# A change to a kernel

A Trainium2 kernel in Tile. Each change is traced through the code before it is run; then its result is given, and at the end why.

## The inputs

From the reference program:

~~~python
D_MODEL = 1024
BATCH = 1
SEQ = 256
DEPTH = 4
GRID_W = 64
CTX_LEN = 256
N_MIXERS = 3
N_A = (DEPTH + 2) // 3
N_B = (DEPTH + 1) // 3
N_C = DEPTH // 3
N_MOD = 6
SSD_EXPAND = 2
D_INNER = SSD_EXPAND * D_MODEL
SSD_HEADDIM = 64
SSD_HEADS = D_INNER // SSD_HEADDIM
SSD_GROUPS = 4
SSD_HPG = SSD_HEADS // SSD_GROUPS
SSD_STATE = 128
SSD_CONV_W = 5
SSD_CHUNK = 128
SSD_CONV_DIM = D_INNER + 2 * SSD_GROUPS * SSD_STATE
SSD_IN_DIM = D_INNER + SSD_CONV_DIM + 2 * SSD_HEADS
ATTN_HEAD_DIM = 64
ATTN_Q_HEADS = D_MODEL // ATTN_HEAD_DIM
ATTN_KV_HEADS = 4
ATTN_GROUP = ATTN_Q_HEADS // ATTN_KV_HEADS
ATTN_WINDOW = 128
ATTN_BLOCK = 128
ATTN_BAND = ATTN_BLOCK + 2 * ATTN_WINDOW
ATTN_QKV_DIM = (ATTN_Q_HEADS + 2 * ATTN_KV_HEADS) * ATTN_HEAD_DIM
ROPE_BASE = 10000.0
ROPE_FREQS = ATTN_HEAD_DIM // 4
GMLP_WIDTH = 2 * D_MODEL
GMLP_GROUPS = 8
GMLP_GROUP_DIM = GMLP_WIDTH // GMLP_GROUPS
GMLP_CHUNK = 128
FFN_HIDDEN = -(-8 * D_MODEL // (3 * 256)) * 256
~~~

The reference program's inputs, by name, type and shape:

~~~text
x: float32 [1, 256, 1024]
c: float32 [1, 1024]
ctx: float32 [1, 256, 1024]
c_ctx: float32 [1024]
w_mod: float32 [4, 1024, 6144]
b_mod: float32 [4, 6144]
norm_g: float32 [4, 2, 1024]
final_g: float32 [1024]
ssd_w_in: float32 [2, 1024, 5184]
ssd_conv_w: float32 [2, 5, 3072]
ssd_conv_b: float32 [2, 3072]
ssd_a_log: float32 [2, 2, 32]
ssd_dt_bias: float32 [2, 2, 32]
ssd_d: float32 [2, 32]
ssd_norm_w: float32 [2, 2048]
ssd_w_out: float32 [2, 2048, 1024]
attn_w_qkv: float32 [1, 1024, 1536]
attn_sink: float32 [1, 16]
attn_w_o: float32 [1, 1024, 1024]
gmlp_w_in: float32 [1, 1024, 4096]
gmlp_ln_g: float32 [1, 2048]
gmlp_ln_b: float32 [1, 2048]
gmlp_w_s: float32 [1, 8, 128, 128]
gmlp_b_s: float32 [1, 8, 128]
gmlp_w_out: float32 [1, 2048, 1024]
ffn_w_in: float32 [4, 1024, 5632]
ffn_w_out: float32 [4, 2816, 1024]
~~~

## The kernel

This version passes the check below. Parts that the changes do not touch are left out, as marked.

~~~python
from contextlib import ExitStack
import numpy as np
import concourse.bass as bass
import concourse.tile as tile
from concourse import mybir
from concourse._compat import with_exitstack
F32 = mybir.dt.float32
F32R = mybir.dt.float32r
BF16 = mybir.dt.bfloat16
I32 = mybir.dt.int32
AF = mybir.ActivationFunctionType
ALU = mybir.AluOpType
AX = mybir.AxisListType
PSUM = bass.MemoryType.PSUM
P = 128
D = 1024
KD = D // P
T = 512
HT = 256
DEPTH = 4
DI = 2048
NH = 32
FH = 2816
NF = FH // P
FPARTS = (8, 7, 7)
CTX, LAT = 0, 1
NEG = -3.0e38
LOG1P_TERMS = 8
DT_LEAST = 1.0e-37
RAW_BUFS = 3
PIECE = 512
NORM_LEAD = 1000
POOL_ROWS = 1
SG_BUFS = 2
SS_BUFS = {"E": 2, "W": 4, "xw": 3, "yt": 3, "st": 5, "bt": 2, "ct": 3, "xt": 3, "bm": 1, "cu": 1, "cl": 1}
SS_TURN = (
# ... lines 37 to 39 left out
SS_OUT = ((0, 0), (0, 1), (1, 0), (1, 1)) + tuple((hv, m) for m in range(2, 8) for hv in range(2))
EARLY = 2
MOD_RATE = 3
OUT_POOL = 1
MOD_EARLY = 2
GQP = (0, 1)
XWA = tuple((d, c) for d in range(2) for c in range(4))
XWP = ((), ((1, 3),))
XGP = (0, 0)
WEP = ((), ())
LOP = (1, 1)
SHARE = ((0, 5), (0, 6), (0, 7))
SHARE_LO = 1
YT_MM = 0
YP_LATE = 0
YT_COPY = 1
SLOTS = ((2,) * 9 + (1,) * 4 + (2, 1, 1), (4, 4, 4, 4, 2, 2, 2, 2))
TSP = ((), ())
QF_BUFS = 7
P4_BUFS = 4
SOFT_AHEAD = 3
SC_MM = (3,)
SC_FROM = 4
SPLIT_BUFS = 4
TAIL_POOL = (5, 7)
C_BMOD = 0
C_NG = C_BMOD + DEPTH * 48
C_FG = C_NG + DEPTH * 16
C_CW = C_FG + 8
C_CB = C_CW + 2 * 5 * 24
C_NW = C_CB + 2 * 24
C_LG = C_NW + 2 * 16
C_LB = C_LG + 16
C_CV = C_LB + 16
C_DTB = C_CV + 16
NPAR = C_DTB + 2
PAD = 16
K_ID, K_ONE = 0, 128
NK0 = 256
K_LE, K_GE, K_GT, K_LT = 256, 384, 512, 640
# ... lines 80 to 82 left out
K_SG, K_CM = 1664, 2304
NKALL = 2560
def half(h):
    return slice(h * HT, (h + 1) * HT)
class Builder:
    def __init__(self, ctx, tc, ap):
        self.ctx, self.tc, self.nc, self.ap = ctx, tc, tc.nc, ap
        nc = self.nc
        pool = lambda name, bufs=1, **kw: ctx.enter_context(tc.tile_pool(name=name, bufs=bufs, **kw))
        self.cp = pool("cp")
        self.sp = pool("sp", 2)
        self.wp = pool("wp")
# ... lines 95 to 99 left out
        self.par = cp.tile([P, NPAR + PAD], F32, name="par")[:, :NPAR]
        nc.sync.dma_start(self.par, ap["pars"])
        self.k0 = cp.tile([P, NK0], F32, name="k0")
# ... lines 103 to 105 left out
        self.h = [cp.tile([P, KD, HT], F32, name=f"h{i}") for i in range(2)]
# ... lines 107 to 110 left out
        self.a_hi = self.a_lo = None
        self.acc, self.sqlast = {}, None
        self.plan = []
        self.ready = {}
        self.emitted = 0
        self.ahead = 2
        self.lo_eng = nc.vector
        self.lo_alt = None
    def chunk(self, src, n, narrow=False):
        self.plan.append((src, n, bool(narrow)))
        return len(self.plan) - 1
    def load(self, src, n):
        raw = self.wp.tile([P, 1024], F32, tag="raw", name="raw", bufs=RAW_BUFS)
        self.nc.sync.dma_start(raw[:, :n], src)
        return raw
    def pump(self, upto):
        nc = self.nc
        while self.emitted < min(upto + 1, len(self.plan)):
# ... lines 129 to 132 left out
            hi, lo = (
                self.wp.tile([P, 1088], F32R, tag=f"{nm}{i}", name=f"{nm}{i}", bufs=1)[:, s : s + 1024]
# ... lines 135 to 143 left out
    def get(self, idx):
        self.pump(idx + self.ahead)
        return self.ready.pop(idx)
    def mm3(self, out, wh, wl, xh, xl, first, last):
        nc = self.nc
        nc.tensor.matmul(out, wh, xh, start=first, stop=False)
        nc.tensor.matmul(out, wh, xl, start=False, stop=False)
        self.last_mm = nc.tensor.matmul(out, wl, xh, start=False, stop=last).ins
# ... lines 152 to 170 left out
    def product(self, w, ks, rhs, mcols, t0, t1, epi):
        hi, lo = w
        acc = self.pm.tile([P, 512], F32, tag="mm", name="mm")
        o = acc[:mcols, : t1 - t0]
        for j, k in enumerate(ks):
            xh, xl = rhs(k, slice(t0, t1))
            sl = slice(j * mcols, (j + 1) * mcols)
            self.mm3(o, hi[:, sl], lo[:, sl], xh, xl, j == 0, j == len(ks) - 1)
        epi(t0, t1, o)
    def rhs_a(self, k, sl):
        return self.a_hi[:, k, sl], self.a_lo[:, k, sl]
    def split(self, hi, lo, src, scale=None):
        nc = self.nc
        if scale is None:
            nc.scalar.copy(hi, src)
            nc.vector.tensor_tensor(out=lo, in0=src, in1=hi.bitcast(F32), op=ALU.subtract)
        else:
            nc.scalar.activation(hi, src, AF.Identity, scale=scale)
            nc.vector.scalar_tensor_tensor(lo, src, scale, hi.bitcast(F32), ALU.mult, ALU.subtract)
    def rsqrt(self, v, n, mul, add, root=None):
        nc, sp = self.nc, self.sp
        x = sp.tile([P, 8], F32, tag="rq_x", name="rq_x")[:, :n]
        nc.vector.tensor_scalar(x, v, mul, add, ALU.mult, ALU.add)
        y = sp.tile([P, 8], F32, tag="rq_y", name="rq_y")[:, :n]
        t = sp.tile([P, 8], F32, tag="rq_t", name="rq_t")[:, :n]
# ... lines 196 to 198 left out
        else:
            nc.vector.tensor_scalar(t.bitcast(I32), x.bitcast(I32), 1, None, ALU.arith_shift_right)
            nc.vector.tensor_scalar(y.bitcast(I32), t.bitcast(I32), -1.0, float(0x5F3759DF), ALU.mult, ALU.add)
        for _ in range(3 if root is None else 1):
            nc.vector.tensor_tensor(out=t, in0=y, in1=y, op=ALU.mult)
            nc.vector.scalar_tensor_tensor(t, t, -0.5, x, ALU.mult, ALU.mult)
            nc.vector.scalar_tensor_tensor(y, t, 1.5, y, ALU.add, ALU.mult)
        return y
    def to_row(self, out, r, n):
        for i in range(n):
            self.nc.tensor.matmul(
                out[:, i * P : (i + 1) * P], r[:, i : i + 1].to_broadcast([P, P]), self.ident, start=True, stop=True
            )
    def sq(self, hf, m, first, adder=None, apart=False):
        nc = self.nc
        src = self.h[hf][:, m, :]
        if first:
            self.acc[hf] = self.sp.tile([P, HT], F32, tag=f"sqacc{hf}", name="sqacc", bufs=1)
            nc.scalar.activation(self.acc[hf], src, AF.Square)
        else:
            t = self.sp.tile([P, HT], F32, tag="sqt", name="sqt", bufs=2)
            nc.scalar.activation(t, src, AF.Square)
            if apart:
                self.sqlast = t
                return
            eng = adder or (nc.vector if m >= KD - 2 else nc.gpsimd)
            eng.tensor_tensor(out=self.acc[hf], in0=self.acc[hf], in1=t, op=ALU.add)
    def resid(self, m, hf, src, g, last, apart=False):
        h = self.h[hf][:, m, :]
        self.nc.vector.scalar_tensor_tensor(h, src, g[:, hf, m : m + 1], h, ALU.mult, ALU.add)
        if last:
            self.sq(hf, m, m == 0, apart=apart)
    def rms(self, *hfs, root=None):
        nc = self.nc
        st = self.ps.tile([P, 512], F32, tag="s", name="st")
        n = 2 * len(hfs)
        for i in range(n):
            parts = [self.acc[hfs[i // 2]]] + ([self.sqlast] if self.sqlast is not None else [])
            for t in parts:
                nc.tensor.matmul(
                    st[:, i : i + 1], t[:, (i % 2) * P : (i % 2 + 1) * P], self.ones[:, 0:1],
                    start=t is parts[0], stop=t is parts[-1],
                )
        return self.rsqrt(st[:, 0:n], n, 1.0 / D, 1e-6, root)
    def rms_row(self, *hfs, root=None):
        r = self.rms(*hfs, root=root)
        row = self.ps.tile([P, 512], F32, tag="s", name="row")
        self.to_row(row, r, 2 * len(hfs))
        return row
    def new_a(self):
        self.a_hi = self.ap_.tile([P, KD, T], F32R, tag="a_hi", name="a_hi")
        self.a_lo = self.ap_.tile([P, KD, T], F32R, tag="a_lo", name="a_lo")
    def norm(self, hf, A, S):
        with self.tc.high_priority(NORM_LEAD):
            self.norm_(hf, A, S)
    def norm_(self, hf, A, S):
        self.norm_tiles(hf, A, S, self.rms_row(hf)[:, :HT], range(KD))
    def norm_tiles(self, hf, A, S, row, ks):
        nc = self.nc
        for k in ks:
            a, b = A[:, hf, k : k + 1], S[:, hf, k : k + 1]
            t = self.sp.tile([P, HT], F32, tag="nt", name="nt", bufs=2)
            nc.vector.scalar_tensor_tensor(t, self.h[hf][:, k, :], a, row, ALU.mult, ALU.mult)
            hi = self.a_hi[:, k, half(hf)]
            nc.scalar.activation(hi, t, AF.Identity, bias=b)
            nc.vector.scalar_tensor_tensor(self.a_lo[:, k, half(hf)], t, b, hi.bitcast(F32), ALU.add, ALU.subtract)
    def norm_shared(self, hf, A, S, rows, k):
        nc = self.nc
        t = self.sp.tile([P, HT], F32, tag="sqt", name="ns", bufs=2)
        nc.gpsimd.tensor_tensor(out=t, in0=self.h[hf][:, k, :], in1=rows, op=ALU.mult)
        nc.scalar.activation(t, t, AF.Identity, bias=S[:, hf, k : k + 1], scale=A[:, hf, k : k + 1])
        hi, lo = self.a_hi[:, k, half(hf)], self.a_lo[:, k, half(hf)]
        nc.scalar.copy(hi, t)
        (nc.gpsimd if SHARE_LO else nc.vector).tensor_tensor(out=lo, in0=t, in1=hi.bitcast(F32), op=ALU.subtract)
    def raw_start(self, mod):
        self.new_a()
        for i in range(2):
            self.split(self.a_hi[:, :, HT + i], self.a_lo[:, :, HT + i], mod[:, 3, LAT, :])
    def raw_tile(self, m, mod):
        self.split(self.a_hi[:, m, :HT], self.a_lo[:, m, :HT], self.h[LAT][:, m, :], mod[:, 4, LAT, m : m + 1])
    def mod_finish(self, layer, seg, ks=slice(0, 8)):
        nc = self.nc
        m = self.mod[layer][:, seg, :, ks]
        n = ks.stop - ks.start
        c0 = C_BMOD + layer * 48 + seg * 8
        b = self.par[:, c0 + ks.start : c0 + ks.stop]
        nc.vector.tensor_tensor(out=m, in0=m, in1=b.unsqueeze(1).to_broadcast([P, 2, n]), op=ALU.add)
        if seg in (1, 4):
            c0 = C_NG + (layer * 2 + (seg == 4)) * 8
            g = self.par[:, c0 + ks.start : c0 + ks.stop]
            nc.vector.scalar_tensor_tensor(m, m, 1.0, g.unsqueeze(1).to_broadcast([P, 2, n]), ALU.add, ALU.mult)
    def mod_alloc(self, layer):
        self.mod[layer] = self.cp.tile([P, 6, 2, 8], F32, tag="mod", name="mod", bufs=2)
    def mod_first(self, layer, pool):
        nc, m = self.nc, self.mod[layer]
        src = self.ap["w_mod0"][:, : 2 * D].rearrange("k (s c) -> k s c", s=2)
        for hb in range(2):
            acc = self.ps.tile([P, 512], F32, tag="s", name="macc")
            for j in range(KD):
                if j % 2 == 0:
                    w2 = pool.tile([P, 4, 512], F32, tag="xg", name="mw", bufs=4)
                w = w2[:, 2 * (j % 2) : 2 * (j % 2) + 2, :]
                nc.sync.dma_start(w, src[j * P : (j + 1) * P, :, hb * 512 : (hb + 1) * 512])
                for q in range(4):
                    mm = nc.tensor.matmul(
                        acc[32 * q : 32 * q + 32, :256], self.cm[:, j, :], w[:, q // 2, (q % 2) * 256 : (q % 2 + 1) * 256],
                        start=(j == 0), stop=(j == KD - 1), tile_position=(0, 32 * q),
                    )
                if j < KD - 1:
                    yield mm.ins
            rows = self.sp.tile([P, HT], F32, tag="nt", name="rows", bufs=2)
            nc.vector.tensor_copy(rows, acc[:, :256])
            tp = self.pt.tile([P, 2, P], F32, tag="t", name="mtp")
            for i in range(2):
# ... lines 313 to 323 left out
    def mod_steps(self, layer, segs):
        nc = self.nc
        acc = self.ps.tile([P, 512], F32, tag="s", name="macc")
        for j in range(KD):
            for s in range(2):
                c0 = segs[s] * 1024
                w = self.load(self.ap["w_mod0"][j * P : (j + 1) * P, c0 : c0 + 1024], 1024)
                for q in (2 * s, 2 * s + 1):
                    nc.tensor.matmul(
                        acc[32 * q : 32 * q + 32, :], self.cm[:, j, :], w[:, (q % 2) * 512 : (q % 2 + 1) * 512],
                        start=(j == 0), stop=(j == KD - 1), tile_position=(0, 32 * q),
                    )
            if j < KD - 1:
                yield
        rows = self.wp.tile([P, 1024], F32, tag="raw", name="rows", bufs=RAW_BUFS)[:, :512]
        nc.vector.tensor_copy(rows, acc)
        tp = self.pt.tile([P, 4, P], F32, tag="t", name="mtp")
        for i in range(4):
            nc.tensor.transpose(tp[:, i, :], rows[:, i * P : (i + 1) * P], self.ident)
        m = self.mod[layer]
        tv = tp.rearrange("p i (q r) -> p q i r", q=4)
        for s in range(2):
            for v in range(2):
                nc.vector.tensor_copy(
                    m[:, segs[s], v, :].rearrange("p (a i) -> p a i", a=2), tv[:, 2 * s : 2 * s + 2, :, v]
                )
        for s in range(2):
            self.mod_finish(layer, segs[s])
        yield
    def mod_vector(self, layer, t, w, junk, after):
        nc = self.nc
        seg, j = t // 8, t % 8
        ld = nc.sync.dma_start(w, self.ap["w_modT"][layer, t])
        if after is not None:
            self.tc.add_manual_dep(
                ld.ins, after.ins.name, mybir.DependencyInfo(mybir.DependencyClass.Sync, mybir.DependencyReason.DATA),
                reason="spread over the products",
            )
        for v in range(2):
            nc.vector.scalar_tensor_tensor(
                junk, w, 1.0, self.cb[:, v, :], ALU.mult, ALU.mult, accum_out=self.mod[layer][:, seg, v, j : j + 1]
            )
        if j == 7:
            self.mod_finish(layer, seg)
    def mod_operand(self, cb):
        nc = self.nc
        self.cb = cb
        for v, n in enumerate(("c_ctx", "c")):
            nc.sync.dma_start(cb[:, v, :], self.ap[n].partition_broadcast(P))
        cv = cb.rearrange("p v n -> p (v n)")
        nc.scalar.activation(cv, cv, AF.Silu)
    def ffn(self, layer, toks, bg=(), mid=None):
# ... lines 376 to 379 left out
        bg = list(bg)
        raw = {}
        nmt = 2 * NF - 8
        step = -4
        done = 0
        after = None
        with (
            tc.tile_pool(name="ffn", bufs=1, reuse_waits="tile") as fp,
            tc.tile_pool(name="ffr", bufs=1, reuse_waits="tile") as rp,
        ):
            t0 = 0
            for pi, np_ in enumerate(FPARTS):
                ids = self.ffn_ids[layer][pi]
                hid, gate = {}, {}
                def epi(m, a, b, o):
                    nonlocal step, done, after
                    i = m // 2
                    if m % 2 == 0:
                        if (i, "g") not in gate:
                            gate[i, "g"] = fp.tile([P, T], F32, tag="sg", name="sg", bufs=3)
                        after = nc.scalar.activation(gate[i, "g"][:, a:b], o, AF.Silu)
                    else:
                        s = gate[i, "g"]
                        nc.vector.tensor_tensor(out=s[:, a:b], in0=s[:, a:b], in1=o, op=ALU.mult)
                        keep(i, s[:, a:b], a, b)
                    step += 1
                    while i < np_ - 2 and done < len(bg) and done * nmt < step * len(bg):
                        bg[done](after)
                        done += 1
                def keep(i, s, a, b):
                    if i not in hid:
                        hid[i] = (
                            fp.tile([P, T], F32R, tag="hh", name="hh", bufs=FPARTS[0] + 2),
                            fp.tile([P, T], F32R, tag="hl", name="hl", bufs=FPARTS[0] + 2),
                        )
                    self.split(hid[i][0][:, a:b], hid[i][1][:, a:b], s)
                def epi_raw(m, a, b, o):
                    if pi == 0 and m == 0:
                        raw["r"] = self.rms(LAT)
                        raw["o"] = o
                        return
                    if pi == 0 and m == 1:
                        row = self.ps.tile([P, 512], F32, tag="s", name="row")
                        self.to_row(row, raw["r"], 2)
                        raw["row"] = rp.tile([P, HT], F32, name="rawrow")
                        nc.scalar.copy(raw["row"], row[:, :HT])
                        raw_one(0, raw.pop("o"))
                    raw_one(m, o)
                def raw_one(m, o):
                    i = m // 2
                    t = rp.tile([P, HT], F32, tag="sg", name="sg", bufs=4)
                    c = rp.tile([P, 1], F32, tag="sc", name="sc", bufs=4)
                    nc.vector.tensor_copy(c, o[:, HT + 1 : HT + 2])
                    nc.vector.tensor_tensor(out=t, in0=o[:, :HT], in1=raw["row"], op=ALU.mult)
                    if m % 2 == 0:
                        nc.scalar.activation(t, t, AF.Silu, bias=c)
                        gate[i, "g"] = t
                    else:
                        nc.vector.scalar_tensor_tensor(t, t, c, gate[i, "g"], ALU.add, ALU.mult)
                        keep(i, t, HT, T)
# ... lines 440 to 443 left out
                def rhs_h(k, sl):
                    return hid[k][0][:, sl], hid[k][1][:, sl]
                fin = pi == len(FPARTS) - 1
                def epi_o(m, a, b, o):
                    for hf in hfs:
                        lo, hi_ = max(a, hf * HT), min(b, (hf + 1) * HT)
                        if lo < hi_:
                            self.resid(m, hf, o[:, lo - a : hi_ - a], mod[:, 5], fin, last and m == KD - 1)
                self.linear(ids[1], range(np_), rhs_h, epi_o, toks=toks, split_last=4 if (fin and not last) else 0,
                            mid=mid if fin else None)
    def ssd(self, layer, jj, lat_only, mid):
        nc, tc = self.nc, self.tc
        with tc.tile_pool(name="ssx", bufs=1, reuse_waits="tile") as xp:
            if layer == 0:
                first = self.mod_first(0, xp)
            self.xg = [xp.tile([P, 4, 512], F32, tag="xg", name=f"xg{g}", bufs=4) for g in range(4)]
            with (
                tc.tile_pool(name="ssc", bufs=1, reuse_waits="tile") as sp,
                tc.tile_pool(name="sss", bufs=1, reuse_waits="tile") as self.ss,
            ):
                if layer == 0:
                    self.cm = sp.tile([P, T], F32, tag="gq", name="cm", bufs=1)[:, :HT].rearrange("p (k c) -> p k c", k=KD)
                    nc.vector.memset(self.cm, 0.0)
                    for v in range(2):
                        nc.vector.tensor_copy(self.cm[:, :, v], self.cs[:, v, :])
# ... lines 469 to 474 left out
                def turn(kk):
                    if kk < len(SS_TURN):
                        gh, gl = (
                            sp.tile([P, T], F32R, tag=t, name=nm, bufs=SS_BUFS[t])
                            for t, nm in zip(SS_TURN[kk], ("gh", "gl"))
                        )
                    else:
                        i = kk - len(SS_TURN)
                        if i % 2 == 0:
                            self.gx = xp.tile([P, 4, 512], F32R, tag="xg", name="gx", bufs=4)
                        gh, gl = (self.gx[:, 2 * (i % 2) + q, :] for q in range(2))
                    sl = slice(c0 * P, T)
                    nw = self.par[:, C_NW + jj * 16 + kk : C_NW + jj * 16 + kk + 1]
                    v = lambda t: t[:, sl].rearrange("p (c t) -> p c t", t=P)
                    self.split(v(gh), v(gl), self.gated(kk, c0), nw)
                    gt[kk] = (gh, gl)
                self.ssd_scan(layer, jj, lat_only, sp, first if layer == 0 else None, turn)
                for kk in range(16):
                    if kk not in gt:
                        turn(kk)
                late = {}
                def row_sums():
                    ssq = self.ps.tile([P, 512], F32, tag="s", name="ssq")
                    for i, c in enumerate(chs):
                        nc.tensor.matmul(
                            ssq[:, i : i + 1], self.gsq[:, c * P : (c + 1) * P], self.ones[:, 0:1], start=True, stop=True
                        )
                    r = self.rsqrt(ssq[:, :n], n, 1.0 / DI, 1e-6)
                    late["r"] = r
                def row_scale():
                    rp = self.ps.tile([P, 512], F32, tag="s", name="rp")
                    self.to_row(rp, late["r"], n)
                    rrow = sp.tile([P, T], F32, tag="st", name="rrow", bufs=SS_BUFS["st"])
                    nc.scalar.copy(rrow[:, c0 * P :], rp[:, : n * P])
                    late["row"] = rrow
                mod = self.mod[layer]
                acc, w = {}, {}
                def part(m, hv, a, b):
                    if hv == 0:
                        acc[m] = self.pm.tile([P, 512], F32, tag="mm", name="mm")[:, : b - a]
                    if (m, hv) not in w:
                        w[m, hv] = self.get(self.ssd_out_ids[jj][m, hv])
                    hi, lo = w[m, hv]
                    for j in range(8):
                        gh, gl = gt[hv * 8 + j]
                        sl = slice(j * P, (j + 1) * P)
                        last = (hv, j) == (1, 7)
                        self.mm3(acc[m], hi[:, sl], lo[:, sl], gh[:, a:b], gl[:, a:b], (hv, j) == (0, 0), last)
                def done(m, a, b):
                    t = sp.tile([P, T], F32, tag="E", name="ot", bufs=SS_BUFS["E"])
                    after = nc.vector.tensor_tensor(out=t[:, a:b], in0=late["row"][:, a:b], in1=acc.pop(m), op=ALU.mult)
                    for hf in hfs:
                        lo, hi_ = max(a, hf * HT), min(b, (hf + 1) * HT)
                        if lo < hi_:
                            self.resid(m, hf, t[:, lo:hi_], mod[:, 2], True)
                    if lat_only:
                        if m == 0:
                            self.raw_start(mod)
                        self.raw_tile(m, mod)
                    for _ in range(MOD_RATE):
                        if bg:
                            bg.pop(0)(after)
                tok = (toks[0][0], T)
                bg = []
                if layer == 0:
                    self.mod_operand(xp.tile([P, 2, D], F32, tag="xg", name="cb", bufs=4))
                    mw = xp.tile([P, 2, D], F32, tag="xg", name="mw", bufs=4)
                    mj = sp.tile([P, D], BF16, tag="gq", name="mj", bufs=1)
                    bg = [lambda after, t=t: self.mod_vector(0, t, mw[:, t % 2, :], mj, after) for t in range(24, 40)]
                    self.lo_alt = nc.gpsimd if OUT_POOL else None
                    for _ in range(MOD_EARLY):
                        bg.pop(0)(None)
                for i, (hv, m) in enumerate(SS_OUT):
                    if not lat_only and m >= 6:
                        break
                    part(m, hv, *tok)
# ... lines 551 to 556 left out
                if not lat_only:
                    for a, b in ((0, HT), (HT, T)):
                        if a:
                            assert not bg
                            self.lo_alt = None
# ... lines 562 to 566 left out
    def start(self, layer, first, ids, epi):
        nc, tc, mod = self.nc, self.tc, self.mod[layer]
        fed = [next(first) for _ in range(KD)]
        self.new_a()
        with tc.issue_after(fed[4]):
            r = self.rms(CTX, LAT)
        with tc.issue_after(fed[6]):
            row = self.ps.tile([P, 512], F32, tag="s", name="row")
            self.to_row(row, r, 4)
        fed = [next(first)]
        self.pump(2)
        rows = []
        for hf in (CTX, LAT):
            rows.append(self.sp.tile([P, HT], F32, tag=f"sqacc{hf}", name="rows", bufs=1))
            nc.scalar.copy(rows[hf], row[:, half(hf)])
        def norm(hf, k):
            if (hf, k) in SHARE:
                self.norm_shared(hf, mod[:, 1], mod[:, 0], rows[hf], k)
            else:
                self.norm_tiles(hf, mod[:, 1], mod[:, 0], row[:, half(hf)], (k,))
        lower, upper = range(KD // 2), range(KD // 2, KD)
        for k in lower:
            for hf in (CTX, LAT):
                norm(hf, k)
        fed += [next(first) for _ in range(KD - 1)]
        acc = [self.pm.tile([P, 512], F32, tag="mm", name="mm") for _ in range(3)]
        acc.append(self.ps.tile([P, 512], F32, tag="s", name="mm"))
        w = []
        def part(m, ks):
            for k in ks:
                sl = slice(k * P, (k + 1) * P)
                self.mm3(acc[m], w[m][0][:, sl], w[m][1][:, sl], *self.rhs_a(k, slice(0, T)), k == 0, k == KD - 1)
        for m in range(4):
            w.append(self.get(ids[m]))
            with tc.issue_after(fed[KD - 1]):
                part(m, lower)
        assert next(first, None) is None
        with tc.high_priority(NORM_LEAD):
            for k in upper:
                for hf in (CTX, LAT):
                    norm(hf, k)
        for m in range(4):
            if m < 2:
                part(m, upper)
            else:
                with tc.issue_after(self.last_mm):
                    part(m, upper)
            epi(m, 0, T, acc[m])
    def ssd_scan(self, layer, jj, lat_only, sp, first, turn_out):
        nc = self.nc
        par = self.par
        tri = sp.tile([P, 4, P], F32, name="tri")
        LE, GE, GT, LT = (tri[:, i, :] for i in range(4))
        bt, ct = {}, {}
        dbc = self.ss.tile([P, NH], F32, name="dbc")
        ids = self.ssd_in_ids[jj]
        self.lo_eng = nc.gpsimd
        al = sp.tile([P, T], F32, tag="cu", name="al", bufs=SS_BUFS["cu"])[:, :64]
        dtm = self.ss.tile([P, 4, 64], F32, name="dtm")
        dam = sp.tile([P, 512], F32, tag="yt", name="dam", bufs=SS_BUFS["yt"])[:, :256].rearrange("p (c h) -> p c h", c=4)
        lnd = sp.tile([P, T], F32, tag="cl", name="lnd", bufs=SS_BUFS["cl"])[:64, :]
        def epi_dt(m, a, b, o):
            t = sp.tile([P, T], F32, tag="E", name="dtx", bufs=SS_BUFS["E"])
            nc.scalar.activation(t[:64, :], o, AF.Identity, bias=par[:64, C_DTB + jj : C_DTB + jj + 1])
            x = self.pt.tile([P, 512], F32, tag="t", name="dtp")[:, :256]
            for c in range(4):
                nc.tensor.transpose(x[:, c * 64 : c * 64 + 64], t[:64, c * P : (c + 1) * P], self.ident[:64, :64])
            u = lambda nm, tag: sp.tile([P, T], F32, tag=tag, name=nm, bufs=SS_BUFS[tag])[:, :256]
# ... lines 635 to 664 left out
            yt = self.pt.tile([P, 512], F32, tag="t", name="ytp")
# ... lines 666 to 669 left out
        def conv(t, a, b, o, dst):
            def w(k):
                c = (C_CW + (jj * 5 + k) * 24 if k < 5 else C_CB + jj * 24) + t
                return par[:, c : c + 1]
# ... lines 674 to 684 left out
            th = sp.tile([P, T], F32, tag="xt", name="th", bufs=SS_BUFS["xt"])[:, a:b]
            nc.scalar.activation(th, y[:, a:b], AF.Tanh)
            nc.vector.scalar_tensor_tensor(y[:, a:b], th, 1.0, y[:, a:b], ALU.add, ALU.mult)
        def epi_x(m, a, b, o):
            xt = sp.tile([P, T], F32, tag="xt", name="xt", bufs=SS_BUFS["xt"])
            conv(m, a, b, o, xt)
            flush()
            turn.append((m, a, b, xt))
        def flush():
            if not turn:
                return
            m, a, b, xt = turn.pop()
            c0, c1 = a // P, b // P
            tp = self.pt.tile([P, 512], F32, tag="t", name="xtp")
            for c in range(c0, c1):
                nc.tensor.transpose(tp[:, c * P : (c + 1) * P], xt[:, c * P : (c + 1) * P], self.ident)
            nc.scalar.copy(
                self.xg[m // 4][:, c0:c1, (m % 4) * P : (m % 4 + 1) * P],
                tp[:, a:b].rearrange("p (c t) -> p c t", t=P),
            )
        def bc(i):
            def epi(m, a, b, o):
                flush()
                tag = ("bt", "ct")[i % 2]
                dst = (bt, ct)[i % 2][i // 2] = sp.tile([P, T], F32, tag=tag, name=tag, bufs=SS_BUFS[tag])
                conv(16 + 4 * (i % 2) + i // 2, a, b, o, dst)
                mod_step()
            self.linear([ids["bc"][i]], range(KD), self.rhs_a, epi, toks=tlat if i % 2 else ((0, T),))
# ... lines 713 to 720 left out
        bg = [self.mod_steps(layer, (2, 5))] if layer == 0 else []
        def mod_step():
            while bg and next(bg[0], self) is self:
                bg.pop(0)
        def step(epi, off):
            def run(m, a, b, o):
                epi(m + off, a, b, o)
                mod_step()
            return run
        self.linear(ids["x"][4:8], range(KD), self.rhs_a, step(epi_x, 4))
        cm = sp.tile([P, T], F32, tag="W", name="cm", bufs=SS_BUFS["W"])[:, : 2 * P]
        nc.sync.dma_start(cm, self.ap["consts"][:, K_CM : K_CM + 2 * P])
        cs = self.ps.tile([P, 512], F32, tag="s", name="cs")[:64, :]
# ... lines 734 to 740 left out
        rest = sp.tile([P, T], F32, tag="W", name="rest", bufs=SS_BUFS["W"])[:64, :]
        def thirds(src, name):
            tags = ("W", "xw", "yt")
            parts = [
                sp.tile([P, T], F32, tag=t, name="part", bufs=SS_BUFS[t])[:64, : T // 2].bitcast(BF16) for t in tags
# ... lines 746 to 750 left out
            out = self.dp.tile([64, 3, T], BF16, tag=name, name=name)
# ... lines 752 to 758 left out
        for d in range(2):
            pe = self.ps.tile([P, 512], F32, tag="s", name="pe")
# ... lines 761 to 764 left out
            ex.append(self.ss.tile([P, 3, 4, 32], F32, name=f"ex{d}"))
# ... lines 766 to 768 left out
        for d in range(2):
            w = self.ss.tile([P, 4, 32], F32, name=f"wdt{d}")
# ... lines 771 to 773 left out
        ks = sp.tile([P, T], F32, tag="E", name="ks", bufs=SS_BUFS["E"])
        nc.sync.dma_start(ks, self.ap["consts"][:, K_SG : K_SG + T])
        kl = sp.tile([P, T], F32, tag="E", name="kl", bufs=SS_BUFS["E"])
        nc.sync.dma_start(kl[:, :P], self.ap["consts"][:, K_SG + T : K_SG + T + P])
        self.sg_t = [self.ss.tile([P, T], BF16, name=f"sgt{i}") for i in range(SG_BUFS)]
        self.sg_s = [self.ss.tile([P, T], BF16, name=f"sgs{i}") for i in range(2)]
# ... lines 780 to 794 left out
    def scan(self, lat_only, sp, bt, ct, dtm, ex, wdt, dbc, GT, ids, turn_out, fill):
# ... lines 796 to 800 left out
        bm, cb, st, mats, parts = {}, {}, {}, {}, {}
        units = [(g, c) for g in range(4) for c in ych]
        def weighted(g, d, c):
            h0 = g * 8
            xw = sp.tile([P, 512], F32, tag="xw", name="xw", bufs=SS_BUFS["xw"])
            (nc.gpsimd if (d, c) in XWP[lat_only] else nc.vector).tensor_tensor(
                out=v3(xw), in0=v3(self.xg[g][:, c, :]), in1=hb(wdt[d][:, c, h0 : h0 + 8]), op=ALU.mult
            )
            return xw
        def advance(g, d, c, prev):
            h0 = g * 8
            xw = weighted(g, d, c)
            u = self.ps.tile([P, 512], F32, tag="s", name="u")
            nc.tensor.matmul(u, bm[g][:, ck(c)], xw, start=True, stop=True)
            n = sp.tile([P, 512], F32, tag="st", name="st", bufs=SS_BUFS["st"])
            if prev is None:
                nc.scalar.copy(n, u)
            else:
                nc.gpsimd.tensor_tensor(out=v3(n), in0=v3(prev), in1=hb(ex[d][:, 2, c, h0 : h0 + 8]), op=ALU.mult)
                nc.vector.tensor_tensor(out=n, in0=n, in1=u, op=ALU.add)
            return n
        def prep(g):
            btp = self.pt.tile([P, 512], F32, tag="t", name="btp")
            for c in range(4):
                nc.tensor.transpose(btp[:, ck(c)], bt[g][:, ck(c)], self.ident)
            bm[g] = sp.tile([P, 512], F32, tag="bm", name="bm", bufs=SS_BUFS["bm"])
            nc.scalar.copy(bm[g], btp)
            if lat_only:
                for d in range(2):
                    u = self.ps.tile([P, 512], F32, tag="s", name="u")
                    for c in (d, 1 - d):
                        nc.tensor.matmul(u, bm[g][:, ck(c)], weighted(g, d, c), start=c == d, stop=c != d)
                    n = st[g, d, 2 + d] = sp.tile([P, 512], F32, tag="st", name="st", bufs=SS_BUFS["st"])
# ... lines 834 to 840 left out
        def prep_c(g):
            cbp = self.ps.tile([P, 512], F32, tag="s", name="cbp")
# ... lines 843 to 845 left out
            cb[g] = sp.tile([P, 512], F32, tag="cu", name="cbs", bufs=SS_BUFS["cu"])
            nc.scalar.copy(cb[g][:, c0 * P :], cbp[:, c0 * P :])
            junk = sp.tile([P, 512], F32, tag="cl", name="junk", bufs=SS_BUFS["cl"])
            dg = self.ss.tile([P, 4], F32, tag="dg", name="dg", bufs=2)
# ... lines 850 to 860 left out
        def prep2(g):
            st[g, 0, 3] = advance(g, 0, 2, st[g, 0, 2])
            st[g, 1, 2] = advance(g, 1, 3, st[g, 1, 3])
        def attend(g, c):
# ... lines 865 to 878 left out
            for hh in range(2):
                hs = g * 8 + hh * 4
                seg = []
                for d in range(2):
                    rows = slice(32 * (2 * hh + d), 32 * (2 * hh + d) + 15)
                    sd = self.ps.tile([P, 512], F32, tag="s", name="seg")
# ... lines 885 to 890 left out
                w = sp.tile([P, 512], F32, tag="W", name="w", bufs=SS_BUFS["W"])
# ... lines 892 to 897 left out
        def heads(g, c, ms):
            yp = self.pt.tile([P, 512], F32, tag="t", name="yp")
            for h in range(8):
                f = 64 * (h % 2)
                nc.tensor.matmul(
                    yp[f : f + 64, ck(h // 2)], self.xg[g][:, c, h * 64 : h * 64 + 64], ms[h // 4][:, ck(h % 4)],
                    start=True, stop=True, tile_position=(0, f),
                )
            return yp
        def combine(g, c):
            h0, xg = g * 8, self.xg[g]
            ms = mats.pop((g, c))
            y = sp.tile([P, 512], F32, tag="yt", name="y", bufs=SS_BUFS["yt"])
# ... lines 911 to 913 left out
            for d, s in terms:
                yo = self.ps.tile([P, 512], F32, tag="s", name="yo")
                nc.tensor.matmul(yo, ct[g][:, ck(c)], s, start=True, stop=True)
                t = sp.tile([P, 512], F32, tag="yt", name="yt", bufs=SS_BUFS["yt"])
# ... lines 918 to 923 left out
        def finish(g, c):
            y, yp, ms = parts.pop((g, c))
            if YP_LATE:
                yp = heads(g, c, ms)
            yt = (self.pm if YT_MM else self.pt).tile([P, 512], F32, tag="mm" if YT_MM else "t", name="gtp")
            for j in range(4):
                nc.tensor.transpose(yt[:, ck(j)], y[:, ck(j)], self.ident)
            if YT_COPY:
                nc.scalar.copy(y, yt)
                nc.vector.tensor_tensor(out=self.xg[g][:, c, :], in0=yp, in1=y, op=ALU.add)
            else:
                nc.vector.tensor_tensor(out=self.xg[g][:, c, :], in0=yp, in1=yt, op=ALU.add)
        c0 = ych[0]
        tn = slice(c0 * P, T)
        def gate(i):
            def epi(m, a, b, zp):
                sz = sp.tile([P, T], F32, tag="xw", name="sz", bufs=SS_BUFS["xw"])[:, a:b]
# ... lines 941 to 944 left out
                if i == 0:
                    self.gsq = sp.tile([P, T], F32, name="gsq")
                    nc.scalar.activation(self.gsq[:, tn].rearrange("p (c t) -> p c t", t=P), v, AF.Square)
                else:
                    q = sp.tile([P, T], F32, name="gq", tag="gq", bufs=1)
# ... lines 950 to 973 left out
        self.lo_alt = None
# ... lines 975 to 979 left out
    def gated(self, kk, c0):
        return self.xg[kk // 4].rearrange("p c (j t) -> p c j t", t=P)[:, c0:, kk % 4, :]
    def attention(self, layer, jj, mid):
# ... lines 983 to 985 left out
        with (
            tc.tile_pool(name="att", bufs=1, reuse_waits="tile") as tp,
            tc.tile_pool(name="ats", bufs=1, reuse_waits="tile") as ts,
        ):
            k2 = ts.tile([P, NK2], F32, name="k2")
# ... lines 991 to 993 left out
            snk = ts.tile([P, 16], F32, name="snk")
            nc.sync.dma_start(snk, self.ap["attn_sink"][jj].partition_broadcast(P))
            nsk = ts.tile([P, 16], F32, name="nsk")
            nc.vector.tensor_scalar(nsk, snk, -1.0, None, ALU.mult)
            vt = tp.tile([P, 4, 256], F32, name="vt")
            K = [
                (tp.tile([P, T], F32R, name=f"kh{g}"), tp.tile([P, T], F32R, name=f"kl{g}")) for g in range(4)
# ... lines 1001 to 1003 left out
            Q = {}
            def rope(dst, a, b, o):
                nc.scalar.copy(dst[:, a:b], o)
                if b <= HT:
                    return
                rp = self.pt.tile([P, 512], F32, tag="t", name="rp")
                nc.tensor.matmul(rp[:, :HT], rot, dst[:, HT:], start=True, stop=True)
                t = ts.tile([P, HT], F32, tag="rt", name="rt", bufs=1)
                nc.vector.tensor_tensor(out=t, in0=rp[:, :HT], in1=sin, op=ALU.mult)
                nc.vector.tensor_tensor(out=dst[:, HT:], in0=dst[:, HT:], in1=cos, op=ALU.mult)
                nc.vector.tensor_tensor(out=dst[:, HT:], in0=dst[:, HT:], in1=t, op=ALU.add)
            kf = [tp.tile([P, T], F32, tag="qf", name=f"kf{m}", bufs=QF_BUFS) for m in range(2)]
            def twice(src, s):
                f = tp.tile([P, T], F32, tag="qf", name="two", bufs=QF_BUFS)
                for i in range(2):
                    nc.sync.dma_start(f[64 * i : 64 * i + 64, :], src[64 * s : 64 * s + 64, :])
                return f
            def epi_k(m, a, b, o):
                rope(kf[m], a, b, o)
                if b <= HT:
                    return
                for s in range(2):
                    f = twice(kf[m], s)
                    kh, kl = K[2 * m + s]
                    nc.scalar.copy(kh, f)
                    nc.vector.tensor_tensor(out=kl[:64, :], in0=f[:64, :], in1=kh[:64, :].bitcast(F32), op=ALU.subtract)
            def epi_q(m, a, b, o):
                qf = tp.tile([P, T], F32, tag="qf", name="qf", bufs=QF_BUFS)
                rope(qf, a, b, o)
                for s in range(2):
                    f = twice(qf, s)
                    q = tp.tile([P, T], F32R, tag="q", name="q", bufs=16)
                    nc.scalar.copy(q, f)
                    nc.vector.tensor_tensor(out=q[64:, :], in0=f[64:, :], in1=q[64:, :].bitcast(F32), op=ALU.subtract)
                    Q[2 * m + s] = q
            wk = [self.get(i) for i in ids["k"]]
            wv = [self.get(i) for i in ids["v"]]
            for hf in (CTX, LAT):
# ... lines 1042 to 1045 left out
                for c in (2 * hf, 2 * hf + 1):
                    vp = self.pm.tile([P, 512], F32, tag="mm", name="vp")
# ... lines 1048 to 1058 left out
            def soft(qt, g):
                nk = 2 if qt < 2 else 4
                w = nk * P
                p4 = tp.tile([P, 4, T], F32, tag="p4", name="p4", bufs=P4_BUFS)
                sm = ts.tile([P, 4], F32, tag="sm", name="sm", bufs=2)
                nm = ts.tile([P, 4, 4], F32, tag="nm", name="nm", bufs=2)
                for r in range(4):
                    hd = 4 * g + r
                    q = Q[hd]
                    if r in SC_MM and (qt, g) not in units[:SC_FROM]:
                        sc = self.pm.tile([P, 512], F32, tag="mm", name="sc")
                    else:
                        sc = self.ps.tile([P, 512], F32, tag="s", name="sc")
# ... lines 1072 to 1097 left out
            def turn(qt, g, kt):
                p4 = probs[qt, g]
                tps = self.pt.tile([P, 512], F32, tag="t", name="tps")
                with tc.issue_after(self.last_mm):
                    for r in range(4):
                        nc.tensor.transpose(tps[:, r * P : (r + 1) * P], p4[:, r, kt * P : (kt + 1) * P], self.ident)
                pt = tp.tile([P, 512], F32, tag="qf", name="pt", bufs=QF_BUFS)
                if kt == 3:
                    nc.vector.tensor_copy(pt, tps)
                else:
                    nc.scalar.copy(pt, tps)
                return pt
            def values(qt, pr, pt0):
                nk = len(pt0)
                pv = self.pm.tile([P, 512], F32, tag="mm", name="pv")
# ... lines 1113 to 1137 left out
            def epi_o(m, a, b, o):
                for hf in (CTX, LAT):
                    lo, hi_ = max(a, hf * HT), min(b, (hf + 1) * HT)
                    if lo < hi_:
                        self.resid(m, hf, o[:, lo - a : hi_ - a], mod[:, 2], True)
            self.linear(ids["o"], range(KD), self.rhs_a, epi_o, split_last=4, mid=mid)
    def gmlp(self, layer, jj, mid):
# ... lines 1145 to 1147 left out
        with (
            tc.tile_pool(name="gml", bufs=1, reuse_waits="tile") as gp,
            tc.tile_pool(name="gms", bufs=1, reuse_waits="tile") as gs,
        ):
            wst = gp.tile([P, 8, P], F32, name="wst")
            bsb = gp.tile([P, 8, P], F32, name="bsb")
            nc.sync.dma_start(bsb, self.ap["gmlp_b_s"][jj].rearrange("g t -> (g t)").partition_broadcast(P).rearrange("p (g t) -> p g t", g=8))
            rsb = gp.tile([P, 8, P], F32, name="rsb")
            nc.sync.dma_start(wst, self.ap["w_sT"][jj])
            for q in range(2):
                rp = self.ps.tile([P, 512], F32, tag="s", name="rsp")
# ... lines 1159 to 1162 left out
            v = [gp.tile([P, DI], F32, tag="v", name=f"v{c}", bufs=4) for c in range(4)]
            bst = [gs.tile([P, 4, 6], F32, tag="bst", name=f"bst{c}", bufs=4) for c in range(4)]
            for q in range(4):
                wz = [self.get(i) for i in ids["v"][q]]
                for c in range(4):
                    vp = self.pm.tile([P, 512], F32, tag="mm", name="vp")
# ... lines 1169 to 1178 left out
            for c in range(4):
                mv = gs.tile([P, 2], F32, tag="mv", name="mv", bufs=2)
# ... lines 1181 to 1185 left out
            for hv in range(2):
                gt = {}
                for jl in range(8):
                    j = hv * 8 + jl
                    def epi_u(m, a, b, o, j=j, jl=jl):
                        u = gp.tile([P, T], F32, tag="u", name="u", bufs=2)
                        nc.scalar.activation(u, o, AF.Gelu)
                        g = j // 2
                        sv = self.ps.tile([P, 512], F32, tag="s", name="sv")
# ... lines 1195 to 1199 left out
                        bt = gs.tile([P, P], F32, tag="bt", name="bt", bufs=2)
# ... lines 1201 to 1203 left out
                        s = gp.tile([P, T], F32, tag="s", name="s", bufs=2)
# ... lines 1205 to 1210 left out
                        gh = gp.tile([P, T], F32R, tag="gh", name="gh", bufs=9)
                        gl = gp.tile([P, T], F32R, tag="gl", name="gl", bufs=9)
# ... lines 1213 to 1215 left out
                def epi_o(m, a, b, o):
                    for hf in (CTX, LAT):
                        lo, hi_ = max(a, hf * HT), min(b, (hf + 1) * HT)
                        if lo < hi_:
                            self.resid(m, hf, o[:, lo - a : hi_ - a], mod[:, 2], hv == 1)
# ... lines 1221 to 1227 left out
        for layer in range(DEPTH):
# ... lines 1229 to 1275 left out
    def build(self):
# ... lines 1277 to 1279 left out
        self.ap_ = self.ctx.enter_context(tc.tile_pool(name="ap", bufs=1))
        self.cs = self.cp.tile([P, 2, KD], F32, name="cs")
# ... lines 1282 to 1286 left out
        def norm1(layer):
            def run():
                self.new_a()
                self.norm(CTX, self.mod[layer][:, 1], self.mod[layer][:, 0])
            return run
        def norm2(layer):
            def run():
                if layer % 3 != 1:
                    self.new_a()
                self.norm(CTX, self.mod[layer][:, 4], self.mod[layer][:, 3])
            return run
        for layer in range(DEPTH):
# ... lines 1299 to 1309 left out
            if not last:
                self.norm(LAT, mod[:, 4], mod[:, 3])
                self.mod_alloc(layer + 1)
                with tc.tile_pool(name="mv", bufs=1, reuse_waits="tile") as mp:
                    self.mod_operand(mp.tile([P, 2, D], F32, name="cb"))
                    def bg(t):
                        def run(after):
                            w = mp.tile([P, D], F32, tag="mw", name="mw", bufs=2)
                            self.mod_vector(layer + 1, t, w, mp.tile([P, D], BF16, tag="mj", name="mj", bufs=1), after)
                        return run
# ... lines 1320 to 1322 left out
        eps = self.sp.tile([P, 1], F32, tag="eps", name="eps", bufs=1)
        nc.vector.memset(eps, 1e-6)
        root = self.sp.tile([P, 1], F32, tag="root", name="root", bufs=1)
        nc.scalar.activation(root, eps, AF.Sqrt)
        row = self.rms_row(LAT, root=eps)
        o = self.ap_.tile([P, KD, HT], F32, tag="a_lo", name="o")
        rows = self.sp.tile([P, HT], F32, tag="nt", name="rows", bufs=2)
# ... lines 1330 to 1340 left out
def body(ctx: ExitStack, tc: tile.TileContext, ap):
    Builder(ctx, tc, ap).build()
# ... lines 1343 to 1370 left out
def lay_out(i):
    g = {n: np.asarray(v) for n, v in i.items()}
    A = np.ascontiguousarray
# ... lines 1374 to 1384 left out
    def st(w, kp=None):
        n, K, M = w.shape
        return A(w.reshape(n, K // P, P, M // P, P).transpose(0, 3, 2, 1, 4)).reshape(n, M // P, P, K)
    def mv(w, width):
        n, K, M = w.shape
        per = 1024 // width
        t = w.reshape(n, K // P // per, per, P, M // width, width).transpose(0, 4, 1, 3, 2, 5)
        return A(t).reshape(n, M // width, K // P // per, P, 1024)
    def half_k(w):
        n, K, M = w.shape
        t = st(w).reshape(n, M // P, P, 2, K // 2).transpose(0, 3, 1, 2, 4)
        return A(t)
# ... lines 1397 to 1428 left out
def kernel(**inputs):
# ... lines 1430 to 1433 left out
    for name, a in lay_out(inputs).items():
        a = np.ascontiguousarray(a)
        arrays["in_" + name] = a
        ap[name] = nc.dram_tensor("in_" + name, a.shape, mybir.dt.from_np(a.dtype), kind="ExternalInput").ap()
    ap["out"] = nc.dram_tensor("out_0", (P, KD, HT), F32, kind="ExternalOutput").ap()
# ... lines 1439 to 1444 left out
~~~

## The check

Each version is built for the chip and then run in the instruction-level simulator with its race detector on. The run must end, and the outputs must be finite and agree with the reference within bounds. A version can fail by a data race, a semaphore race, a deadlock, NaN or inf, wrong values, a read of memory that it has not written, or a refusal by the build. The simulator fills memory that was never written with NaN and refuses most reads of bytes that still belong to an earlier tile. Tile gives a tile its slot at its first write; tiles of one tag take their slots in the order in which the code first writes them, while other ready work may be reordered; a deadlock over slots is found when the kernel is built.

## Change 1, to the kernel above

~~~diff
--- before.py
+++ after.py
@@ -39,9 +39,7 @@
 )
 SS_OUT = ((0, 0), (0, 1), (1, 0), (1, 1)) + tuple((hv, m) for m in range(2, 8) for hv in range(2))
 EARLY = 2
-MOD_RATE = 3
-OUT_POOL = 1
-MOD_EARLY = 2
+MOD_RATE = 2
 GQP = (0, 1)
 XWA = tuple((d, c) for d in range(2) for c in range(4))
 XWP = ((), ((1, 3),))
@@ -276,6 +274,12 @@
             self.split(self.a_hi[:, :, HT + i], self.a_lo[:, :, HT + i], mod[:, 3, LAT, :])
     def raw_tile(self, m, mod):
         self.split(self.a_hi[:, m, :HT], self.a_lo[:, m, :HT], self.h[LAT][:, m, :], mod[:, 4, LAT, m : m + 1])
+    def cond_operand(self, sp):
+        nc = self.nc
+        self.cm = sp.tile([P, T], F32, tag="gq", name="cm", bufs=1)[:, :HT].rearrange("p (k c) -> p k c", k=KD)
+        nc.vector.memset(self.cm, 0.0)
+        for v in range(2):
+            nc.vector.tensor_copy(self.cm[:, :, v], self.cs[:, v, :])
     def mod_finish(self, layer, seg, ks=slice(0, 8)):
         nc = self.nc
         m = self.mod[layer][:, seg, :, ks]
@@ -462,10 +466,7 @@
                 tc.tile_pool(name="sss", bufs=1, reuse_waits="tile") as self.ss,
             ):
                 if layer == 0:
-                    self.cm = sp.tile([P, T], F32, tag="gq", name="cm", bufs=1)[:, :HT].rearrange("p (k c) -> p k c", k=KD)
-                    nc.vector.memset(self.cm, 0.0)
-                    for v in range(2):
-                        nc.vector.tensor_copy(self.cm[:, :, v], self.cs[:, v, :])
+                    self.cond_operand(sp)
                 chs = (2, 3) if lat_only else (0, 1, 2, 3)
                 hfs = (LAT,) if lat_only else (CTX, LAT)
                 toks = ((HT, T),) if lat_only else ((0, T),)
@@ -522,7 +523,7 @@
                         self.mm3(acc[m], hi[:, sl], lo[:, sl], gh[:, a:b], gl[:, a:b], (hv, j) == (0, 0), last)
                 def done(m, a, b):
                     t = sp.tile([P, T], F32, tag="E", name="ot", bufs=SS_BUFS["E"])
-                    after = nc.vector.tensor_tensor(out=t[:, a:b], in0=late["row"][:, a:b], in1=acc.pop(m), op=ALU.mult)
+                    nc.vector.tensor_tensor(out=t[:, a:b], in0=late["row"][:, a:b], in1=acc.pop(m), op=ALU.mult)
                     for hf in hfs:
                         lo, hi_ = max(a, hf * HT), min(b, (hf + 1) * HT)
                         if lo < hi_:
@@ -531,19 +532,14 @@
                         if m == 0:
                             self.raw_start(mod)
                         self.raw_tile(m, mod)
-                    for _ in range(MOD_RATE):
-                        if bg:
-                            bg.pop(0)(after)
+                    if bg is not None:
+                        for _ in range(MOD_RATE):
+                            next(bg, None)
                 tok = (toks[0][0], T)
-                bg = []
+                bg = None
                 if layer == 0:
-                    self.mod_operand(xp.tile([P, 2, D], F32, tag="xg", name="cb", bufs=4))
-                    mw = xp.tile([P, 2, D], F32, tag="xg", name="mw", bufs=4)
-                    mj = sp.tile([P, D], BF16, tag="gq", name="mj", bufs=1)
-                    bg = [lambda after, t=t: self.mod_vector(0, t, mw[:, t % 2, :], mj, after) for t in range(24, 40)]
-                    self.lo_alt = nc.gpsimd if OUT_POOL else None
-                    for _ in range(MOD_EARLY):
-                        bg.pop(0)(None)
+                    self.cond_operand(sp)
+                    bg = self.mod_steps(layer, (3, 4))
                 for i, (hv, m) in enumerate(SS_OUT):
                     if not lat_only and m >= 6:
                         break
@@ -557,8 +553,7 @@
                 if not lat_only:
                     for a, b in ((0, HT), (HT, T)):
                         if a:
-                            assert not bg
-                            self.lo_alt = None
+                            assert bg is None or next(bg, self) is self
                             mid()
                         for hv, m in SS_OUT[i:]:
                             part(m, hv, a, b)
~~~

### Trace

**Step 1. The diff in order.**
- Constants: `MOD_RATE` goes from 3 to 2; `OUT_POOL` and `MOD_EARLY` are removed.
- New method `cond_operand(sp)`: tile `cm`, tag "gq", bufs=1, [128,512] F32, used as [128, 8, 32]; memset plus two copies from `self.cs`.
- `ssd` head: the inline block becomes `self.cond_operand(sp)`.
- `done`: `after` is dropped; the background becomes `next(bg, None)` twice per call.
- Output phase: `cb` and `mw` (tag "xg"), `mj` (tag "gq") and `lo_alt = nc.gpsimd` go. Added are a second `cond_operand(sp)` and `mod_steps(layer, (3, 4))`, which uses PSUM tag "s" (`macc`), PSUM tag "t" (`mtp`), SBUF tag "raw" and DRAM `w_mod0`.
- Second half: the assert becomes `bg is None or next(bg, self) is self`; `lo_alt = None` goes.

**Step 2. Names.** The printed uses of `OUT_POOL` and `MOD_EARLY` are exactly the ones removed. The closure `done` reads `bg`, which is bound before the output loop calls it. For layers other than 0 it is None, and `if bg is not None` covers that. Lines 551 to 556 and 562 to 566 are left out. The hunk context shows no change in them, and nothing more can be said of them.

**Step 3. Does the first `cond_operand` differ?** Its body is the same four statements with the same tag, shape and order. `KD` is global, and `self.cm` is bound before `first` is advanced in `start`. It is the same program.

**Step 4. Second `cm`: who holds the "gq" slot?** The tag has one slot. Its users in written order are the first `cm`, then the `q` tiles of `gate` (`name="gq", tag="gq", bufs=1`), then the new `cm`. `SS_BUFS` has no "gq" key, so `turn` (`bufs=SS_BUFS[t]`) cannot put a live `gh` or `gl` there. The last `q` is needed only for the sum into `self.gsq`, which is traced in the scan, before this code. The memset therefore waits only for earlier work. The slot is 512·4 = 2048 bytes per partition; the removed `mj` was 1024·2 = 2048, so there is no growth.

Could leftover steps of `mod_steps(layer, (2, 5))` read the new `cm`? That generator is local to `ssd_scan`, and the output phase never advances it.

**Step 5. Contents of `cm`.** The memset writes all 256 columns, then `cm[:, :, 0]` and `cm[:, :, 1]`, each [128,8], take `self.cs[:, v, :]`, also [128,8]. `cs` lives in `cp`, which stays open, and the first `cm` had read it already. Columns 2..31 of every j are 0, so each stationary operand [128,32] is fully defined. The race between the vector writes and the PE reads is ordered by tile dependencies.

**Step 6. How often does the generator run?** It yields after j = 0..6, seven times, and once at the end: 8 yields. The ninth `next` finds it exhausted.
- done(0): j=0 and j=1. `macc` gets start=True in each of four quadrants at j=0.
- done(1): j=2, 3. done(2): j=4, 5.
- done(3): j=6 and then j=7 with stop, copy, transposes, copies to `mod`, `mod_finish` for 3 and 4, final yield.
- done(4): the first `next` returns the default, and so does the second.

The calls of `done` sit partly in left-out lines. The old code had 16 closures minus 2 early, 14 at 3 per call, and had to satisfy `assert not bg`, so at least five calls come before the assert. Five calls give 10 `next`s, and 9 are enough. In the assert, `next(bg, self)` then returns `self`, which holds.

**Step 7. Are segments 3 and 4 written before they are read?** The readers are `norm2` inside `mid()`, through `self.mod[layer][:, 4]` and `[:, 3]`, and later `self.norm(LAT, ...)`. `mid()` follows the assert, so the writers are traced first and the reads depend on them. `resid` in `done` reads `mod[:, 2]`, filled by (2,5). `raw_start` reads segment 3 only under `lat_only`; layer 0 uses the non-`lat_only` branch with `mid()`, since both CTX and LAT are needed there.

**Step 8. Index arithmetic of (3,4).** For s=0, c0=3072; for s=1, c0=4096, up to 5120. The same tensor is read at c0=5·1024 up to 6144 for segment 5, so both lie inside. `lay_out` is partly left out. The visible addressing, segments 0 and 1 at `: 2 * D` and 2 and 5 at seg·1024, fits one natural column order.

Quadrant q=2s+a holds columns a·512..a·512+511 of segment s. Transpose i takes 128 of them. The destination `(a i)` gives block 4a+i, and the source `tv[:, 2s:2s+2, :, v]` is [128,2,4]. Shapes and positions agree. `mod_finish` adds the bias, and for segment 4 it applies (1+m)·g once. The old `mod_vector` did the same at j == 7, and it is gone for layer 0, so nothing is applied twice.

**Step 9. PSUM accumulation.** `macc` is one bank, 512 fp32 wide. The four matmuls of one j write partitions 32q..32q+31. The Trainium skill's PSUM page says the first matmul's clear covers the bank only on the quadrants written, so start in quadrant 1 leaves quadrant 0's sums alone. The products of `part` between j steps go to `pm` tiles, which are other banks. All four matmuls use the full K=128, hence no different row tiles in one bank. `tensor_copy(rows, acc)` reads 128 fully written partitions.

**Step 10. Deadlock over slots?** `macc` holds one "s" slot from done(0) to done(3). Other "s" tiles near it are `ssq` and `rp`. `late["row"]` is an SBUF copy needed by done(0), so both are traced and read earlier. After that, the printed output loop takes only "mm" tiles, and `mid()` takes "s" after `macc` has been copied out. The pool depths are left out, but no printed line needs a new "s" tile while `macc` waits for it.

"raw" has 3 slots. Each step takes two tiles, read by two matmuls that follow immediately. `pump` interleaves its own raw tiles, whose splits wait for hi/lo slots freed by products traced earlier. Is there a backward edge? A mod load waits on an earlier raw tile, which waits on an earlier split, which waits on earlier `part` matmuls; every edge points backwards. `rows` takes one raw slot at j=7 and is read by four transposes at once. `mtp` is one bank, 4·128·4 = 2048 bytes. There is no cycle.

**Step 11. Removed parts.** The manual dependencies through `after` only paced the loads into `mw`; both sides go together. The "xg" ring loses `cb` and `mw`, and nothing printed after them in `ssd` takes "xg". `self.cb` is read only in `mod_vector`, and `build` calls `mod_operand` before its next use. `lo_alt` is set to None at the end of the scan (`self.lo_alt = None`), so the deleted reset has nothing to undo. Which engine makes the lo part lies in a left-out part of `pump`; None is a value it meets elsewhere.

**Step 12. Operand legality.** `w` is F32 and `self.cm` is F32; output is PSUM fp32 at partitions 0, 32, 64, 96 with matching `tile_position`. VectorE copies take one PSUM input. GpSimd receives no PSUM operand. The result is fp32 matmul sums, as for segments 2 and 5.

**Step 13. Weighing.** No fault was found. The riskiest new access is the memset of the second `cm` in the single "gq" slot, closed by the last `q` having all its readers in the scan. Next is completeness before `mid()`, closed by 10 or more `next`s against 9 and by the assert. What remains open is the left-out lines around the `done` calls and the "s" pool depth. The forecast is a pass.

Verdict before the run: it passes the check (chance of passing: 92 in 100).

### Result

The version passed the check. It also gave the right result on a Trainium2 chip.

## Why change 1 passed

A near version deadlocked:

~~~text
DeadlockException: Deadlock detected!
Tile gq_2289 (needed by I-2290, InstActivation from kernel.py::939) is waiting for a slot of tag 'gq' (without tag= or offset=, a tile's tag is its name) of pool 'ssc' (bufs=1); all of that tag's slots are held by cm_149.
Tile gx_3402 (needed by I-3403, InstActivation from kernel.py::186) is waiting for a slot of tag 'xg' of pool 'ssx' (bufs=4); all of that tag's slots are held by xg0_139, xg1_140, xg2_141, xg3_142.
Tile raw_3558 (needed by I-3559, InstDMACopy from kernel.py::122) is waiting for a slot of tag 'raw' (without tag= or offset=, a tile's tag is its name) of pool 'wp' (bufs=3); all of that tag's slots are held by raw_3546, raw_3550, raw_3554.
[cut]
~~~

From that version to this one:

~~~diff
--- before.py
+++ after.py
@@ -275,4 +275,10 @@
     def raw_tile(self, m, mod):
         self.split(self.a_hi[:, m, :HT], self.a_lo[:, m, :HT], self.h[LAT][:, m, :], mod[:, 4, LAT, m : m + 1])
+    def cond_operand(self, sp):
+        nc = self.nc
+        self.cm = sp.tile([P, T], F32, tag="gq", name="cm", bufs=1)[:, :HT].rearrange("p (k c) -> p k c", k=KD)
+        nc.vector.memset(self.cm, 0.0)
+        for v in range(2):
+            nc.vector.tensor_copy(self.cm[:, :, v], self.cs[:, v, :])
     def mod_finish(self, layer, seg, ks=slice(0, 8)):
         nc = self.nc
@@ -461,8 +467,5 @@
             ):
                 if layer == 0:
-                    self.cm = sp.tile([P, T], F32, tag="gq", name="cm", bufs=1)[:, :HT].rearrange("p (k c) -> p k c", k=KD)
-                    nc.vector.memset(self.cm, 0.0)
-                    for v in range(2):
-                        nc.vector.tensor_copy(self.cm[:, :, v], self.cs[:, v, :])
+                    self.cond_operand(sp)
                 chs = (2, 3) if lat_only else (0, 1, 2, 3)
                 hfs = (LAT,) if lat_only else (CTX, LAT)
@@ -534,5 +537,8 @@
                             next(bg, None)
                 tok = (toks[0][0], T)
-                bg = self.mod_steps(layer, (3, 4)) if layer == 0 else None
+                bg = None
+                if layer == 0:
+                    self.cond_operand(sp)
+                    bg = self.mod_steps(layer, (3, 4))
                 for i, (hv, m) in enumerate(SS_OUT):
                     if not lat_only and m >= 6:
~~~

The easiest place to break is the single slot of tag "gq" (`bufs=1`). Its users in written order are the first `cm`, the `q` of `gate`, and now a second `cm`. `mod_steps` reads its stationary operand as `self.cm[:, j, :]`, so whichever tile `self.cm` names stays held until the last such matmul.

In the near version `bg = self.mod_steps(layer, (3, 4)) if layer == 0 else None` made the output phase read the first `cm`, `cm_149`. That tile could not release "gq" until matmuls written after the scan, while `gq_2289`, an activation's output and likely `q`, needed the slot inside the scan. The sum of squares and the output products come after `q`, so its wait closes a cycle. The message names `cm_149` as holder. The waits of `gx_3402` and `raw_3558` are likely consequences: the `xg` tiles and the last raw loads have readers behind the stalled gate.

Here `self.cond_operand(sp)` stands just before the generator is made. The first `cm` then has no reader beyond the earlier steps, `q` gets the slot, and the second `cm` is first written after it, with the memset and both `self.cs` copies. The rule, a slot is reused only after all its tile's accessors, comes from the message and the code's tags. The chip run also gave the right result.

The trace in hindsight. The forecast was right, and step 4 decided it: it listed the users of "gq" in order and asked about steps that might still read `cm`. It did not say that omitting the second allocation would deadlock, which the near version shows.

Step 13 is loose, not wrong in its conclusion: "10 or more `next`s against 9". Nine `next`s are enough, but the need before the assert is 8: seven yields for j = 0 to 6 and one final yield, after `mod_finish`; the assert's own `next` then finds the end. Five calls at 2 give 10, so the conclusion stands.

Step 4's claim on the last `q`, step 6's count of `done` calls and step 10's "traced and read earlier" for `ssq` and `rp` rest on left-out lines. The passing result settles the open doubt on the "s" pool and the slots.

To carry over. When a generator reading an operand through an attribute is advanced in a later phase, list the users of that operand's single-slot tag in written order. Check that no tile of the tag on which the operand's last reader depends, directly or through other waits, is first written between the operand's allocation and that reader; allocating and refilling the operand again after those tiles breaks the cycle.
